# A change to a kernel

A Trainium2 kernel in raw Bass. Each change is traced through the code before it is run; then its result is given, and at the end why.

## The inputs

From the reference program:

~~~python
D_MODEL = 1024
BATCH = 1
SEQ = 512
DEPTH = 1
CTX_LEN = 256
GRID_W = 64
N_MIXERS = 2
EPS = 1e-6
N_MOD = 6
HG_EXPAND = 128
HG_HEADS = D_MODEL // HG_EXPAND
HG_DV = D_MODEL // HG_HEADS
HG_CHUNK = 64
N_HG_PROJ = 5
POOL_WINDOWS = (2, 4, 8, 16)
POOL_GROUPS = len(POOL_WINDOWS)
POOL_GDIM = D_MODEL // POOL_GROUPS
N_EXPERTS = 16
N_EXPERT_GROUPS = 4
EXPERTS_PER_GROUP = N_EXPERTS // N_EXPERT_GROUPS
TOP_K = 2
D_EXPERT = 256
DEPTH_2 = 2
CHUNK = 64
N_CONV_LAYERS = (DEPTH_2 + 1) // 2
N_GDN_LAYERS = DEPTH_2 // 2
CONV_WIDTH = 3
GDN_HEADS = 8
GDN_HEAD_DIM = D_MODEL // GDN_HEADS
GDN_QK_DIM = GDN_HEADS * GDN_HEAD_DIM
GDN_V_DIM = GDN_HEADS * GDN_HEAD_DIM
GDN_CONV_WIDTH = 4
GDN_IN_DIM = 2 * GDN_QK_DIM + 2 * GDN_V_DIM + 2 * GDN_HEADS
N_GROUPS = 8
EXPERTS_PER_GROUP_2 = 8
N_EXPERTS_2 = N_GROUPS * EXPERTS_PER_GROUP_2
D_EXPERT_2 = D_MODEL // 4
D_SHARED = D_MODEL // 2
MOE_BLOCK = 128
NORM_EPS = 1e-6
_drawn_inputs = setup_inputs
def setup_inputs(seed=0):
    out = dict(first_inputs(seed))
    for name, value in second_inputs(seed + 1).items():
        if name != "x":
            out[name + "_2"] = value
    return out
def setup_inputs(seed=0):
    import zlib
    import numpy as np
    out = dict(_drawn_inputs(seed))
    spreads = {}
    factors = {'ctx': 27.267,
     'c_ctx': 6.793,
     'hg_lb_bwd': 2.975,
     'gdn_norm_w_2': 14.11,
     'moe_group_b_2': 5.052,
     'moe_expert_b_2': 5.57,
     'hg_lb_fwd': 4.157}
    for name, (base, spread) in spreads.items():
        noise = np.random.default_rng([zlib.crc32(name.encode()), seed]).standard_normal(out[name].shape)
        drawn = base * np.exp(spread * noise) if base else spread * noise
        out[name] = __import__('jax').numpy.asarray(drawn.astype(out[name].dtype))
    for name, factor in factors.items():
        out[name] = (out[name] * factor).astype(out[name].dtype)
    return out
~~~

## The kernel

This version passes the check below. Parts that the changes do not touch are left out, as marked.

~~~python
F = 1024
NTOK = 512
NCTX = 256
EPS = 1e-6
class Dry:
    def __getattr__(self, name):
        return lambda *a, **k: self
    def __enter__(self):
        return self
    def __exit__(self, *a):
        return False
    def __gt__(self, other):
        return self
class Line:
    def __init__(self, name, sem, marks):
        self.name, self.sem, self.marks = name, sem, marks
    def begin(self, e):
        self.e, self.n, self.passed = e, 0, {}
    def mark(self, *label):
        self.n += 1
        if label:
            self.marks[label] = (self.sem, self.n)
        return self.sem, 1
    def here(self):
        return (self.sem, self.n)
    def end(self, name):
        self.marks["end", name, self.name] = self.here()
    def wait_ge(self, *marks):
        for m in marks:
            if m is not None and m[1] > self.passed.get(m[0], 0):
                self.e.wait_ge(m[0], m[1])
                self.passed[m[0]] = m[1]
    def skip(self, before):
        if before:
            self.e.wait_ge(self.sem, before)
        if self.n > before:
            self.e.sem_inc(self.sem, self.n - before)
class Arrive:
    def __init__(self, sem, marks):
        self.sem, self.marks, self.n = sem, marks, 0
    def next(self, *label):
        self.n += 1
        if label:
            self.marks[label] = (self.sem, 16 * self.n)
        return self.sem, 16
    def skip(self, e, before):
        if before:
            e.wait_ge(self.sem, 16 * before)
        if self.n > before:
            e.sem_inc(self.sem, 16 * (self.n - before))
class Turn:
    def __init__(self, which, held):
        self.which, self.held, self.n = list(which), held, 0
    def take(self, done):
        i = self.which[self.n % len(self.which)]
        self.n += 1
        before, self.held[i] = self.held.get(i), done
        return i, before
def program(nc, I, out):
    import concourse.bass as bass
    from concourse import mybir
    from contextlib import ExitStack
    f32 = mybir.dt.float32
    f32r = mybir.dt.float32r
    bf16 = mybir.dt.bfloat16
    i32 = mybir.dt.int32
    ACT = mybir.ActivationFunctionType
    ALU = mybir.AluOpType
    AX = mybir.AxisListType.X
    ctx = ExitStack()
    ctx.__enter__()
    def sb(name, shape, dt=f32):
        return ctx.enter_context(nc.sbuf_tensor(name, shape, dt))
    def sem(name):
        return ctx.enter_context(nc.semaphore(name))
    RINGN = 8
    second = {}
    AR0 = RINGN * 2048
    for at_, n in ((2048, 2 * 2048), (6 * 2048 + 1024, 1024), (AR0 + 30976, 1024), (2 * 2048, 2 * 2048), (4 * 2048, 4 * 2048), (AR0 + 23040, 2048), (AR0 + 29184, 512), *((AR0 + o, 4096) for o in (6144, 8192, 12288, 16384, 18432, 20480, 27136)),
                   *((AR0 + o, 6144) for o in (0, 17408, 23552))):
        with nc.sbuf_tensor(f"before{at_}", [128, at_], f32):
            with nc.sbuf_tensor(f"second{at_}", [128, n], f32r) as second[at_]:
                pass
    ring = sb("ring", [128, RINGN * 2048])
    ar = sb("arena", [128, 32256])
    ident, ones, triS, b64 = (sb(n, [128, 128]) for n in ("ident", "ones", "triS", "b64"))
    trib, onesb = (sb(n, [128, 128], bf16) for n in ("trib", "onesb"))
    mf = sb("mf", [128, 128])
    mfi, mbi = sb("mfi", [128, 128], i32), sb("mbi", [128, 128], i32)
    mbc, mbsc, idc = (sb(n, [128, 64]) for n in ("mbc", "mbsc", "idc"))
    levc = [sb(f"lev{n}", [128, 64]) for n in (8, 16, 32, 64)]
    smask = sb("smask", [128, 768])
    iota = sb("iota", [128, 128])
    thr = sb("thr", [128, 24])
    epsc = sb("epsc", [128, 2])
    tok1 = sb("tok1", [128, 4])
    tile128 = sb("tile128", [128, 4])
    wrt = sb("wrt", [128, 584])
    cols = sb("cols", [128, 512])
    sc = sb("sc", [128, 24])
    mod1 = sb("mod1", [128, 96])
    mod2 = sb("mod2", [128, 96])
    nrm = sb("nrm", [128, 64])
    small = sb("small", [128, 256])
    lbc = sb("lbc", [128, 80])
    vec = sb("vec", [128, 432])
    spare = sb("spare", [128, 3072])
    PS = ctx.enter_context(nc.psum_tensor("PS", [128, 8, 512], f32))
    def view(off, *shape):
        n = 1
        for s in shape:
            n *= s
        v = ar[:, off:off + n]
        if len(shape) == 1:
            return v
        names = "abcd"[:len(shape)]
        return v.rearrange(f"p ({' '.join(names)}) -> p {' '.join(names)}", **dict(zip(names, shape)))
    def part(off):
        return second[AR0 + off][:, :].rearrange("p (k n) -> p k n", k=8)
    def bc(a, *shape):
        return a.to_broadcast([a.shape[0], *shape])
    marks, bank_of, slot_of, pair_of = {}, {}, {}, {}
    state = {}
# ... lines 124 to 132 stand in the diff
    def at(*label):
        m = marks.get(label)
        if m is None and not state["dry"]:
            raise KeyError(label)
        return m
    def fresh(dry):
        state.clear()
        state["dry"] = dry
        state["slots"], state["banks"], state["pairs"] = {}, {}, {}
        state["ring"] = {i: Arrive(s, marks) for i, s in enumerate(d_ring + d_more)}
        state["d"] = {n: Arrive(s, marks) for n, s in d_sem.items()}
        state["comb"] = [Arrive(s, marks) for s in d_comb]
        state["over"] = [[Arrive(s, marks) for s in row] for row in d_over]
    def D(name):
        return state["d"][name]
    def banks(*which):
        return Turn(which, state["banks"])
    def slots(*which):
        return Turn(which, state["slots"])
    def meet(line, name):
        line.wait_ge(*(at("end", name, o) for o in ("pe", "ve", "ac", "gp") if o != line.name), line.here())
    def bank(*label):
        return PS[:, bank_of.get(label, 0), :]
    def take(turn, *label, done=None):
        bank_of[label], before = turn.take(done or ("ev", *label))
        if before:
            P.wait_ge(at(*before))
        return PS[:, bank_of[label], :]
    def mm(o, l, r, st, sp):
        return P.e.matmul(o, l, r, start=st, stop=sp)
    def mm3(o, l, r, st, sp):
        mm(o, l[0], r[0], st, False)
        mm(o, l[1], r[0], False, False)
        return mm(o, l[0], r[1], False, sp)
    def tr(o, i):
        return P.e.transpose(o, i, ident[:, :])
    def act(o, i, f, *label, **kw):
        A.wait_ge(A.here())
        A.e.activation(o, i, f, **kw).then_inc(*A.mark(*label))
    def tables():
        A.e.preload_act_table_set("natural_log_exp_and_others")
    def tt(o, a, b, op, *label):
        V.wait_ge(V.here())
        V.e.tensor_tensor(o, a, b, op).then_inc(*V.mark(*label))
    def ts(o, a, s1, s2, op0, op1, *label):
        V.wait_ge(V.here())
        if s2 is None:
            V.e.tensor_scalar(o, a, s1, None, op0).then_inc(*V.mark(*label))
        else:
            V.e.tensor_scalar(o, a, s1, s2, op0, op1).then_inc(*V.mark(*label))
    def stt(o, a, s, b, op0, op1, *label):
        V.wait_ge(V.here())
        V.e.scalar_tensor_tensor(o, a, s, b, op0, op1).then_inc(*V.mark(*label))
    def red(o, a, op, *label):
        V.wait_ge(V.here())
        V.e.tensor_reduce(o, a, AX, op).then_inc(*V.mark(*label))
    def cp(o, a, *label):
        V.wait_ge(V.here())
        V.e.tensor_copy(o, a).then_inc(*V.mark(*label))
    def recip(o, a, *label):
        V.wait_ge(V.here())
        V.e.reciprocal(o, a).then_inc(*V.mark(*label))
    def gtt(o, a, b, op, *label):
        G.wait_ge(G.here())
        G.e.tensor_tensor(o, a, b, op).then_inc(*G.mark(*label))
    def gcp(o, a, *label):
        G.wait_ge(G.here())
        G.e.tensor_copy(o, a).then_inc(*G.mark(*label))
    def fill(o, v, *label):
        G.wait_ge(G.here())
        G.e.memset(o, v).then_inc(*G.mark(*label))
    def sel(o, i, pattern, base, cm, *label, op=ALU.is_ge, fillv=0.0):
# ... lines 205 to 211 stand in the diff
        a = ring[:, s * 2048:s * 2048 + n] if s < RINGN else spare[:, 0:n] if s == SPARE else view(EXTRA[s], n)
        return a.rearrange("p (k n) -> p k n", k=k)
    def load(turn, src, k, done, *label, n=2048):
        slot_of[label], before = turn.take(done)
        if before:
            S.wait_ge(at(*before))
        S.e.dma_start(unit(*label, k=k, n=n), src).then_inc(*state["ring"][slot_of[label]].next("ld", *label))
    def cols_of(w, c0):
        return w[:, c0:c0 + 256].rearrange("(k p) n -> p k n", p=128)
    def load2(turn, src, *label):
        load(turn, src, 8, ("lo", *label), *label)
    def pair(*label):
        i = pair_of.get(label, 0)
        return [second[4 * 2048][:, (2 * i + j) * 2048:(2 * i + j + 1) * 2048].rearrange("p (k n) -> p k n", k=8) for j in range(2)]
    def high(done, *label):
        pair_of[label], before = state["pairs"]["turn"].take(done)
        A.wait_ge(at("ld", *label), at(*before) if before else None)
        act(pair(*label)[0], unit(*label), ACT.Copy, "hi", *label)
    def low(*label):
        hi, lo = pair(*label)
        V.wait_ge(at("ld", *label), at("hi", *label))
        tt(lo, unit(*label), hi.bitcast(f32), ALU.subtract, "lo", *label)
    def low_half(f, *label):
        hi, lo = pair(*label)
        c = slice(4 * f, 4 * f + 4)
        V.wait_ge(at("ld", *label), at("hi", *label))
        tt(lo[:, c, :], unit(*label)[:, c, :], hi[:, c, :].bitcast(f32), ALU.subtract, *(("lo", *label) if f else ()))
    def rsqrt(s, n, *label):
        act(s, s, ACT.Ln, scale=1.0 / n, bias=epsc[:, 0:1])
        act(s, s, ACT.Exp, *label, scale=-0.5)
    crep = [view(15104 + 256 * i, 8, 32) for i in range(2)]
    stage = view(16384, 4, 128)
    xl = view(20480, 4, F)
    xc = view(24576, 2, F)
    rows = lambda v: v.rearrange("(r p) -> r p", p=128)
    BM, N1, N2, LF, LB, CC = 0, 48, 56, 64, 80, 96
    STAGED = ((0, BM, rows(I["b_mod"][0])), (0, N1, rows(I["norm1_g"][0])), (0, N2, rows(I["norm2_g"][0])),
              (0, LF, I["hg_lb_fwd"].rearrange("a (r p) -> (a r) p", p=128)),
              (0, LB, I["hg_lb_bwd"].rearrange("a (r p) -> (a r) p", p=128)),
              (0, CC, rows(I["c"][0])), (0, CC + 8, rows(I["c_ctx"])), (0, CC + 16, rows(I["c_2"][0])),
              (1, 0, I["ada_b_2"].rearrange("a (r p) -> (a r) p", p=128)),
              (1, 96, I["conv_w_2"][0].rearrange("a (r p) -> (a r) p", p=128)),
              (2, 0, I["gdn_conv_w_2"][0].rearrange("a (r p) -> (a r) p", p=128)),
              (3, 0, I["norm_w_2"].rearrange("a b (r p) -> (a b r) p", p=128)),
              (3, 64, rows(I["final_g"])), (3, 72, rows(I["gdn_norm_w_2"][0])))
    colA, colB, colC, colD = (cols[:, j * 128:(j + 1) * 128] for j in range(4))
    ROWV, PLACE, ROWS = {}, {}, []
    place = 0
    for name, src in (("gnorm", I["hg_gnorm"][0]), ("rb", I["router_b"]),
                      ("gb0", I["moe_group_b_2"][0]), ("eb0", I["moe_expert_b_2"][0]),
                      ("gb1", I["moe_group_b_2"][1]), ("eb1", I["moe_expert_b_2"][1]),
                      ("alog", I["gdn_a_log_2"][0]), ("dt", I["gdn_dt_bias_2"][0])):
        n = src.shape[0]
        ROWV[name] = vec[:, place:place + n]
        PLACE[name] = place
        ROWS.append((ROWV[name], src))
        place += n
    mrows = [view(15616 + 256 * i, 256) for i in range(2)]
    m1 = mod1[:, :].rearrange("p (f v) -> p f v", v=2)
    m2 = [mod2[:, 48 * i:48 * i + 48] for i in range(2)]
    rs = small[:, 64:80]
    ABS1 = small[:, 0:48]
    hT = view(0, 8, 768)
    nd, la, lbm, lt, lb = (lbc[:, 16 * i:16 * i + 16] for i in range(5))
    y_ds = {ne: nc.dram_tensor(f"y_d{ne}", ((ne + nov) * c_, F), f32, kind="Internal").ap()
            for ne, c_, nov in ((16, 64, 16),)}
    xn_d = nc.dram_tensor("xn_d", (NTOK, F), f32, kind="Internal").ap()
    x_d = nc.dram_tensor("x_d", (NTOK, F), f32, kind="Internal").ap()
    ALL = range(8)
    mb, mbs, *lev = (view(256 + 128 * i, 128) for i in range(6))
    mfull = view(1280, 128)
    ioti = view(0, 128).bitcast(i32)
    def blockmask(o, b):
        v = o[:, :].rearrange("p (j b) -> p j b", b=b)
        sel(v, ones[:, :].rearrange("p (j b) -> p j b", b=b), [[-b, 128 // b], [0, b]], 0, 1)
        sel(v, v, [[b, 128 // b], [0, b]], b - 1, -1)
    def consts_gp():
        fill(ident[:, :], 0.0)
        fill(ones[:, :], 1.0)
# ... lines 291 to 329 left out
    def mod_pe(n):
        which = MODS[n // 24][1]
        w, g, r = unit("mod", n, k=2), n // 4, n % 4
        b = PS[:, 3, 0:256]
        P.wait_ge(at("ld", "mod", n), at("crep"), at("ev", "mod", g - 1) if r == 0 and g else None)
# ... lines 335 to 358 left out
    def first_sp():
        S.e.dma_start(xc, I["ctx"][0].rearrange("(t p) d -> p t d", p=128)).then_inc(*D("xc").next("ld", "xc"))
        S.e.dma_start(xl, I["x"][0].rearrange("(t p) d -> p t d", p=128)).then_inc(*D("xl").next("ld", "xl"))
        S.wait_ge(at("stage0"))
        for j, r, src in STAGED:
            S.e.dma_start(stage[r:r + src.shape[0], j, :], src).then_inc(*D("stage").next("ld", "stage"))
        turn = slots(*range(8))
        for n in range(8):
            mod_sp(n, turn)
        S.wait_ge(at("ld", "mod", 6))
        load2(slots(1), cols_of(w_in, F), "v", 0)
        S.wait_ge(at("ld", "mod", 7))
        turn = slots(2, 3, 17, 18)
# ... lines 372 to 374 left out
        for o, src in ROWS:
            S.e.dma_start(o, src.partition_broadcast(128)).then_inc(*D("rows").next("ld", "rows"))
    def first_pe():
        turn = state["all"] = banks(0, 1, 2, 4, 5, 6, 7)
        b = take(turn, "cols")
        P.wait_ge(at("ident"), at("ld", "stage"))
# ... lines 381 to 423 left out
    def first_ac():
# ... lines 425 to 428 left out
        A.wait_ge(at("ld", "xc"), at("ld", "xl"), at("eps"))
# ... lines 430 to 450 left out
        turn = slots(1, 0)
# ... lines 452 to 454 left out
        turn = state["all"]
# ... lines 456 to 534 left out
    def value_gp():
# ... lines 536 to 538 left out
        for ne, c_, p in ((16, 64, 128),):
            o = y_ds[ne][ne * c_:, :]
            G.e.dma_start(o.rearrange("(t p) d -> p t d", p=p), bc(zrow[0:p].unsqueeze(1), o.shape[0] // p, F)).then_inc(*D("zero").next("zero"))
# ... lines 542 to 567 left out
    def half_sp(key, h, done):
        c0 = {"q": 0, 0: 2 * F, 1: 3 * F}[key] + 128 * h
        S.wait_ge(at(*done))
        S.e.dma_start(hraw[key], w_in[:, c0:c0 + 128].rearrange("(k p) n -> p k n", p=128)).then_inc(*D(f"z{key}" if key != "q" else "zq").next("ld", "h", key, h))
# ... lines 572 to 576 left out
    def hgrn_sp():
# ... lines 578 to 581 left out
        turn = slots(0, 4)
# ... lines 583 to 585 left out
        for it in range(16):
            if it == 14:
                state["slots"].update({s_: ("ps", "z", 15) for s_ in (1, 2, 3)})
# ... lines 589 to 622 left out
        turn = state["body"]
# ... lines 624 to 670 left out
        for it in range(16):
# ... lines 672 to 693 left out
    def split_ac(key, it, slot):
# ... lines 695 to 700 left out
        A.wait_ge(at("ld", "h", key, h), at("ps", "z", it - 1) if key != "q" and it else None)
# ... lines 702 to 741 left out
    def output_ac(it):
        hc = slice(128 * (it // 2), 128 * (it // 2) + 128)
        A.wait_ge(at("ps", "o", it), at("zero"))
# ... lines 745 to 756 left out
        for it in range(16):
# ... lines 758 to 779 left out
    def split_ve(key, it, slot):
        h = it // 2
        label = ("hq", h) if key == "q" else ("h", it)
        V.wait_ge(at("ld", "h", key, h), at("hi", *label))
# ... lines 784 to 838 left out
        before = None
# ... lines 840 to 870 left out
        for it in range(16):
# ... lines 872 to 900 left out
        for it in range(16):
# ... lines 902 to 974 left out
    ab_d = nc.dram_tensor("ab_d", (3, 2, F), f32, kind="Internal").ap()
# ... lines 976 to 981 left out
    def gate_sp():
        turn = slots(0, 1)
# ... lines 984 to 986 left out
        S.wait_ge(at("ps", "g", 3, 1))
        S.e.dma_start(x, I["x"][0].rearrange("(t p) d -> p t d", p=128)).then_inc(*D("x").next("ld", "x"))
        turn = slots(2, 3, 0)
# ... lines 990 to 1001 left out
        turn = state["all"]
# ... lines 1003 to 1019 left out
    def gate_ve():
# ... lines 1021 to 1026 left out
        V.wait_ge(at("hs"), at("ld", "rows"))
# ... lines 1028 to 1047 left out
        V.wait_ge(at("ld", "x"), at("ev", "g1row", 1))
# ... lines 1049 to 1083 left out
    def gate_gp():
# ... lines 1085 to 1088 left out
        for i, a in enumerate((ABS1[:, 32:48], abn[0][1], abn[1][1])):
            G.e.dma_start(ab_d[i].rearrange("s (k p) -> p s k", p=128), a.rearrange("p (s k) -> p s k", k=8),
                          allow_slow_non_contiguous=True).then_inc(*D("ab_d").next("ab_d"))
        G.wait_ge(at("ab_d"))
        for i, a in enumerate(abm):
            G.e.dma_start(a.rearrange("p (s k) -> p s k", k=8), ab_d[i].rearrange("s (p k) -> p s k", p=128),
                          allow_slow_non_contiguous=True).then_inc(*D("abp").next("ld", "abp"))
# ... lines 1096 to 1173 left out
    def add_rows_ve(proj, name, m):
        for t in range(4):
# ... lines 1176 to 1183 left out
            V.wait_ge(at("sq", name, t))
# ... lines 1185 to 1189 left out
    def add_rows_ac(proj, name, m):
        for t in range(4):
# ... lines 1192 to 1196 left out
            rsqrt(rs[:, t:t + 1], F, "sq", name, t)
# ... lines 1198 to 1200 left out
    class Moe:
        def __init__(self, i, before, NE, ab_, weights, shared, gate_col, router):
# ... lines 1203 to 1208 left out
            self.NP = self.NS + (0 if i else 4)
# ... lines 1210 to 1249 left out
            return o
    MO = [Moe(0, "h", 16, abm[0], (I["moe_w_gate"][0], I["moe_w_up"][0], I["moe_w_down"][0]), None, m1[:, 40:48, 0], [I["router_w"]])]
    for i in range(2):
        MO.append(Moe(i + 1, "cg"[i], 64, abm[i + 1], (I["moe_w_gate_2"][i], I["moe_w_up_2"][i], I["moe_w_down_2"][i]),
                      (I["shared_w_gate_2"][i], I["shared_w_up_2"][i], I["shared_w_down_2"][i]), gts[i][1],
                      [I["moe_group_w_2"][i], I["moe_expert_w_2"][i], I["shared_gate_w_2"][i]]))
    def maybe(line, cond, body, *arrivals):
        n0, passed, a0 = line.n, dict(line.passed), [a.n for a in arrivals]
        with line.e.If(cond):
            body()
        with line.e.Else():
            line.skip(n0)
            for a, b in zip(arrivals, a0):
                a.skip(line.e, b)
        line.passed = passed
    def count_of(m, line):
        line.wait_ge(at("ei", m.i))
        return line.e.value_load(m.nvi[0:1, 0:1], min_val=0, max_val=m.NOV)
    def overflow(m, line, count, body, *arrivals):
        def rest(j):
            body(m.NS + j)
            if j + 1 < m.NV:
                maybe(line, count > m.G_ * (j + 1), lambda: rest(j + 1), *arrivals)
        j0 = m.NP - m.NS
        maybe(line, count > m.G_ * j0, lambda: rest(j0), *arrivals)
    def router_sp(m):
        if m.i:
            S.wait_ge(at("ps", "L", m.i - 1))
        c = 0
        for src in m.router:
            n = src.shape[1]
            S.e.dma_start(m.wr[:, :, c:c + n], src.rearrange("(p k) n -> p k n", p=128), allow_slow_non_contiguous=True).then_inc(*D(f"router{m.i}").next("router", m.i))
            c += n
    def moe_load(m, turn, n, ws, hs_=None):
        if n >= m.NS:
            extra_load(m, turn, n, ws)
            return
        for w in ws:
            for h in hs_ or range(m.G_):
                load(turn, m.weights[w][m.G_ * n + h].rearrange("(p k) n -> p k n", p=128), (8, 8, 2)[w], done_with(m, n, w), "m", m.i, n, w, h)
    def extra_load(m, turn, n, ws):
        S.wait_ge(at("ei", m.i))
        for w in ws:
            for h in range(m.G_):
                src, j = None, m.G_ * (n - m.NS) + h
                if not state["dry"]:
                    e = S.e.value_load(m.eii[0:1, j:j + 1], min_val=0, max_val=m.NE - 1)
                    src = m.weights[w][bass.ds(e, 1)].rearrange("a (p k) n -> p (a k) n", p=128)
                load(turn, src, (8, 8, 2)[w], done_with(m, n, w), "m", m.i, n, w, h)
    def done_with(m, n, w):
        return ("ps", "down", m.i, n) if w == 2 else ("ps", "gu", m.i, n, w)
    def moe_load_more(m, turn, n, count):
        apart = {(0, 0): 8, (0, 1): 11, (1, 0): 13} if m.shared and n == m.NS else {}
        if apart:
            state["slots"][13] = ("ps", "sd", m.i, 3, 1)
        for w in range(3):
            for h in range(m.G_):
                j = m.G_ * (n - m.NS) + h
                wt, k = m.weights[w], (8, 8, 2)[w]
                mine = slots(apart[w, h]) if (w, h) in apart else turn
                arrive = state["ring"][mine.which[mine.n % len(mine.which)]]
                def fetch():
                    src = None
                    if not state["dry"]:
                        e = S.e.value_load(m.eii[0:1, j:j + 1], min_val=0, max_val=m.NE - 1)
                        src = wt[bass.ds(e, 1)].rearrange("a (p k) n -> p (a k) n", p=128)
                    load(mine, src, k, done_with(m, n, w), "m", m.i, n, w, h)
                if h:
                    maybe(S, count > j, fetch, arrive)
                else:
                    fetch()
    SIDE = (1, 2, 1, 2, 2, 1, 2, 1, 0, 2, 2, 2, 2)
    def side_steps(n):
        return SIDE[n] if n < len(SIDE) else 0
    def piece_sp(m, q):
        p, w, h = q // 4, q // 2 % 2, q % 2
        src = m.shared[w][:, 256 * p:256 * p + 256].rearrange("(p h k) n -> p h k n", h=2, k=4)[:, h]
        load(slots(15 + h), src, 4, ("ps", "sh", m.i, p, w, h), "sh", m.i, p, w, h, n=1024)
    def shared_down_sp(m, j):
# ... lines 1329 to 1334 stand in the diff
        expert_sp(m, slots(12), 0, 0, 0)
        expert_sp(m, slots(13), 0, 0, 1)
        for w, h in ((0, 2), (0, 3), (1, 0), (1, 1)):
            expert_sp(m, turn, 0, w, h)
        for q in range(2):
            piece_sp(m, q)
        for n, w, h in ((0, 1, 2), (0, 1, 3), (1, 0, 0), (1, 0, 1)):
            expert_sp(m, turn, n, w, h)
        S.wait_ge(at("xn_d", m.i), at("ps", "h2T", m.i, 3, 1))
# ... lines 1344 to 1353 stand in the diff
        else:
            state["slots"][20] = m.after
            moe_load(m, turn, 0, (0, 1))
            moe_load(m, turn, 1, (0, 1))
            state["slots"].update({8: m.after, 9: None, 10: None, 17: ("ps", "L", m.i), 18: ("ps", "L", m.i)})
            S.wait_ge(at("xn_d", m.i), at("ps", "h2T", m.i, 3, 1))
            moe_load(m, slots(9, 10), 0, (2,))
            S.wait_ge(at("xg", m.i, 0))
            moe_load(m, slots(17, 18), 2, (0,))
            moe_load(m, slots(8), 2, (1,), (0,))
            moe_load(m, turn, 2, (1,), (1,))
        for n in range(m.NP):
            if m.shared and 2 <= n <= 5:
                piece_sp(m, n + 2)
            if m.shared and n in (6, 8):
                if n == 6:
                    state["slots"][11] = ("tokf2", m.i)
                else:
# ... lines 1372 to 1384 stand in the diff
                S.wait_ge(at("x", "m2", t))
                S.e.dma_start(out[0, t * 128:(t + 1) * 128, :], x[:, t, :]).then_inc(*D("out").next("out"))
        elif m.shared:
            S.wait_ge(at("ps", "cm", m.i, m.NB - 1, 3, 1))
        else:
            S.wait_ge(at("comb", m.i, 7))
    def turn_pe(m, n):
        turn = state["units"]
        ba, bb = take(turn, "ta", m.i, n), take(turn, "tb", m.i, n)
        P.wait_ge(at("xg", m.i, n))
        for k in range(8):
            i = tr((ba, bb)[k // 4][:, (k % 4) * 128:(k % 4) * 128 + 128], XG[n % 2][:, k * 128:(k + 1) * 128])
        i.then_inc(*P.mark("ps", "turn", m.i, n))
    def gate_up_pe(m, n, between=None):
        turn = state["units"]
        b2 = take(turn, "gu", m.i, n, 0), take(turn, "gu", m.i, n, 1)
        P.wait_ge(at("ev", "ta", m.i, n), at("ev", "tb", m.i, n))
        for w, b in enumerate(b2):
            P.wait_ge(*(at("ld", "m", m.i, n, w, h) for h in range(m.G_)))
            us = [unit("m", m.i, n, w, h) for h in range(m.G_)]
            for k in range(8):
                for h in range(m.G_):
                    i = mm(b[m.hs2[h], 0:256], XGT[n % 2][:, k, m.C * h:m.C * h + m.W], us[h][:, k, :], k == 0, k == 7)
            i.then_inc(*P.mark("ps", "gu", m.i, n, w))
            if between and w == 0:
                next(between, None)
    def hidden_pe(m, n):
        b = take(state["units"], "hid", m.i, n)
        P.wait_ge(at("ev", "gu", m.i, n, 1))
        for f in range(2):
            i = tr(b[:, f * 128:(f + 1) * 128], AA[n % 2][:, f * 128:(f + 1) * 128])
        i.then_inc(*P.mark("ps", "hid", m.i, n))
    def down_pe(m, n):
        turn = state["units"]
        b2 = take(turn, "down", m.i, n, 0), take(turn, "down", m.i, n, 1)
        P.wait_ge(at("ev", "hid", m.i, n), *(at("ld", "m", m.i, n, 2, h) for h in range(m.G_)))
        us = [unit("m", m.i, n, 2, h, k=2) for h in range(m.G_)]
        for f, b in enumerate(b2):
            for k in range(2):
                for h in range(m.G_):
                    i = mm(b[m.hs2[h], :], AT[n % 2][:, k, m.hs2[h]], us[h][:, k, f * 512:(f + 1) * 512], k == 0, k == 1)
            i.then_inc(*P.mark(*(("ps", "down", m.i, n) if f else ("ps", "down0", m.i, n))))
    def combine_pe(m, n):
        P.wait_ge(at("W", m.i, n), at("ev", "down", m.i, n, 1))
        for t in range(4):
            for f in range(2):
                b = take(state["units"], "cm", m.i, n, t, f)
                for j in range(2):
                    i = mm(b, WT[:, 128 * t:128 * t + 128], YP[j][:, 512 * f:512 * f + 512], j == 0, j == 1)
                i.then_inc(*P.mark("ps", "cm", m.i, n, t, f))
    def shared_pe(m):
        turn = state["side"]
        for p in range(2):
            for w in range(2):
                b2 = [take(turn, "sh", m.i, p, w, f) for f in range(2)]
                for h in range(2):
                    u = unit("sh", m.i, p, w, h, k=4, n=1024)
                    P.wait_ge(at("ld", "sh", m.i, p, w, h))
                    for f, b in enumerate(b2):
                        for k in range(4):
                            P.wait_ge(at("h2", m.i, 4 * h + k))
                            i = mm(b, u[:, k, f * 128:(f + 1) * 128], H2T[:, 4 * h + k, :], h + k == 0, h == 1 and k == 3)
                        if f:
                            i.then_inc(*P.mark("ps", "sh", m.i, p, w, h))
                        yield
        for t in range(4):
            for n in range(2):
                b = take(turn, "sd", m.i, t, n)
                P.wait_ge(at("ld", "sd", m.i, 0), at("ld", "sd", m.i, 1), at("ev", "sh", m.i, 1, 1, 1))
                for k in range(4):
                    i = mm(b, SHA[:, k, t * 128:(t + 1) * 128], unit("sd", m.i, k // 2, k=2)[:, k % 2, n * 512:(n + 1) * 512], k == 0, k == 3)
                i.then_inc(*P.mark("ps", "sd", m.i, t, n))
                yield
    BB = [view(o, 8, 128) for o in (24576, 23552, 23552)]
    def prep_pe(m):
        b = take(state["all"], "crow", m.i)
        P.wait_ge(at("bb", m.i), at("router", m.i))
        for k in range(8):
            i = mm(b[:, 0:m.NR], BB[m.i][:, k, :], m.wr[:, k, :], k == 0, k == 7)
        i.then_inc(*P.mark("ps", "crow", m.i))
    def prep_ve(m, step):
        if step == 0:
            V.wait_ge(at("ld", "abp"))
# ... lines 1468 to 1522 left out
    def moe_pe(m):
# ... lines 1524 to 1555 left out
        for n in range(m.NP):
# ... lines 1557 to 1564 left out
            if m.shared is None and n + 1 < m.NP:
# ... lines 1566 to 1568 left out
            if m.shared and n + 1 < m.NP:
                turn_pe(m, n + 1)
            if m.shared and n == m.NP - 1:
# ... lines 1572 to 1583 left out
        if m.shared is None:
            hidden_pe(m, m.NP - 1)
        down_pe(m, m.NP - 1)
# ... lines 1587 to 1793 left out
            big = RTX[:, 1024:1024 + 8 * NTH].rearrange("p (e n) -> p e n", n=NTH)
            tt(big, bc(f8(pp).unsqueeze(2), 8, NTH), bc(m.th.unsqueeze(1), 8, NTH), ALU.is_ge)
            red(f8(bb), big, ALU.add)
            stt(pp, bb, -float(m.C), pp, ALU.mult, ALU.add)
            ts(ff, bb, 1.0, None, ALU.min, None)
            stt(oo, bb, float(NE - 1), oo, ALU.add, ALU.add)
            tt(oo, oo, ee, ALU.subtract)
            tt(oo, oo, ff, ALU.mult)
            tt(ee, ee, oo, ALU.add)
            if m.i == 0:
                stt(m.yi, ee, float(m.C), pp, ALU.mult, ALU.add, "yi", m.i)
            unit_of(m)
            unit_hots(m, m.NS, m.NB)
            cp(m.rr, pp)
            row_hots(m, "ohtok2", m.i)
            if m.shared:
                shares_ve(m, "share2", m.NV)
        elif step == 2:
            big = RTX[:, 0:NOV * NE].rearrange("p (j e) -> p j e", e=NE)
            V.wait_ge(at("ps", "tok2", m.i))
            if m.shared:
                share_ve(m, "share2", m.NS, m.NB)
            tt(big, bc(m.ove.unsqueeze(1), NOV, NE), bc(iota[:, 0:NOV].unsqueeze(2), NOV, NE), ALU.is_le)
            red(m.ei, big, ALU.add)
            ts(m.eii, m.ei, float(NE - 1), None, ALU.min, None)
            cp(m.nvi, m.ove[:, NE - 1:NE], "ei", m.i)
            index_ve(m, "tok2", m.NS, m.NB, "idx2")
            if m.shared:
                columns_ve(m, m.NS, m.NB)
    def h2T_ve(m, t):
        V.wait_ge(at("ps", "h2T", m.i, t, 0))
        cp(H2T[:, 0:4, t * 128:(t + 1) * 128], bank("h2T", m.i, t, 0).rearrange("p (k s) -> p k s", s=128), "ev", "h2T", m.i, t, 0)
    def moe_ve(m):
        route_ve(m)
        gates_of_ve(m, 0)
        more_places_ve(m, 0)
        more = shared_ve(m) if m.shared else iter(())
        turn_ve(m, 0)
        gates_of_ve(m, 1)
        if m.shared:
            shares_ve(m, "share", m.NS)
            columns_ve(m, 0, m.NS)
            where_ve(m, 0)
            for _ in range(4):
                next(more)
        for n in range(m.NP):
            gate_up_ve(m, n)
            for _ in range(side_steps(n)):
                next(more, None)
            if m.shared and n == 0:
                share_ve(m, "share", 0, m.NS)
            if n:
                hidden_ve(m, n - 1)
            if m.shared is None and n + 1 < m.NP:
                turn_ve(m, n + 1)
            if n:
                down_ve(m, n - 1)
            if m.shared and n + 1 < m.NP:
                turn_ve(m, n + 1)
            if m.shared and n == m.NP - 1:
                hidden_ve(m, n)
            if m.shared and n:
                combine_ve(m, n - 1)
                where_ve(m, n)
            if n < 2:
                more_places_ve(m, n + 1)
        count = count_of(m, V)
        if m.shared is None:
            hidden_ve(m, m.NP - 1)
        down_ve(m, m.NP - 1)
        def one(n):
            turn_ve(m, n)
            if m.shared:
                combine_ve(m, n - 1)
                where_ve(m, n)
            gate_up_ve(m, n)
            hidden_ve(m, n)
            down_ve(m, n)
        overflow(m, V, count, one)
# ... lines 1873 to 1879 stand in the diff
                post(t)
                if t < 2:
                    combine_ve(m, m.NB - 1, (t + 2,))
                if t and m.i == 1:
                    norm_x_ve(name, t - 1)
            if m.i == 1:
                norm_x_ve(name, 3)
            return
        def mix(t):
            V.wait_ge(at("comb", m.i, 2 * t))
            stt(XN[:, t, :], m.ybuf[2 * t], m.w12[:, t, 0:1], x[:, t, :], ALU.mult, ALU.add)
            V.wait_ge(at("comb", m.i, 2 * t + 1))
            stt(x[:, t, :], m.ybuf[2 * t + 1], m.w12[:, t, 1:2], XN[:, t, :], ALU.mult, ALU.add, "mix", m.i, t)
        def final(t):
            V.wait_ge(at("sq", "m0", t))
            stt(x[:, t, :], x[:, t, :], rs[:, t:t + 1], FROW, ALU.mult, ALU.mult, "x", "m0", t)
        V.wait_ge(at("ev", ("row", m.i), 1), at("ev", "frow", 1))
        tiles_ve(mix, final)
    def turn_ac(m, n):
        i, b = n % 2, bank("tb", m.i, n)
        A.wait_ge(at("ps", "turn", m.i, n), at("ps", "gu", m.i, n - 2, 1) if n > 1 else None)
        for k in range(4, 8):
            act(XGT[i][:, k, :], b[:, (k - 4) * 128:(k - 3) * 128], ACT.Identity, "ev", "tb", m.i, n, scale=m.ab[:, k:k + 1], bias=m.ab[:, 8 + k:9 + k])
    def gate_up_ac(m, n):
        A.wait_ge(at("ps", "gu", m.i, n, 0), at("ev", "gu", m.i, n - 2, 1) if n > 1 else None)
        act(SG[n % 2], bank("gu", m.i, n, 0)[:, 0:256], ACT.Silu, "ev", "gu", m.i, n, 0)
    def down_ac(m, n):
        if m.shared:
            for f in range(2):
                A.wait_ge(at("ps", "down" if f else "down0", m.i, n), at("ps", "cm", m.i, n - 1, 3, 1) if n else at("ev", "share", m.i), at("ev", "share2", m.i) if n >= m.NS else None)
                act(YP[0][:, 512 * f:512 * f + 512], bank("down", m.i, n, f), ACT.Copy, "hi", "y", m.i, n, f, scale=m.ws[:, n:n + 1])
            return
        A.wait_ge(at("ev", "down", m.i, n, 1))
        A.e.dma_start(m.y_d[128 * n:128 * n + 128, :], YB[n % 2]).then_inc(*D(f"y{n % 2}").next("y", m.i, n))
    def shared_ac(m):
        for p in range(2):
            for j in range(8):
                if j == 3:
                    for f in range(2):
                        A.wait_ge(at("ps", "sh", m.i, p, 0, 1), at("ps", "gu", m.i, 0, 0))
                        act(SHA[:, 2 * p + f, :], bank("sh", m.i, p, 0, f), ACT.Silu, "ev", "sh", m.i, p, 0, f)
                yield
    def h2T_ac(m, t):
        A.wait_ge(at("xn", m.before, t))
        A.e.dma_start(xn_d[128 * t:128 * t + 128, :], XN[:, t, :]).then_inc(*D(f"xn_d{m.i}").next("xn_d", m.i))
        A.wait_ge(at("ps", "h2T", m.i, t, 1))
        act(H2T[:, 4:8, t * 128:(t + 1) * 128], bank("h2T", m.i, t, 1).rearrange("p (k s) -> p k s", s=128), ACT.Copy, "ev", "h2T", m.i, t, 1)
    def moe_ac(m):
        A.wait_ge(at("ld", "abp"))
        if m.i == 0:
            A.wait_ge(at("ps", "LT", m.i, 3))
            act(m.LT[0:16, :], bank("LT", m.i)[0:16, :], ACT.Copy, "ev", "LT", m.i)
            A.wait_ge(at("ev", "L", m.i))
            act(m.L, m.L, ACT.Exp, "Le", scale=-1.0)
        else:
            A.wait_ge(at("ps", "L", m.i))
            for k in range(8):
                act(H2T[:, k, :], H2T[:, k, :], ACT.Identity, "h2", m.i, k, scale=m.ab[:, k:k + 1], bias=m.ab[:, 8 + k:9 + k])
            A.wait_ge(at("v2", m.i))
            act(m.gl, m.gl, ACT.Exp)
            act(m.sgate, m.sgate, ACT.Exp, scale=-1.0)
            act(m.v12[:, :, 1], m.v12[:, :, 1], ACT.Exp, "v2e", m.i)
        more = shared_ac(m) if m.shared else iter(())
        if m.i == 0:
            row_ac(GROW, ("row", m.i))
        turn_ac(m, 0)
        for n in range(m.NP):
            gate_up_ac(m, n)
            for _ in range(4 * (n == 0) + side_steps(n)):
                next(more, None)
            if n == m.NP - 1:
                for _ in more:
                    pass
                tables()
            if m.shared is None and n + 1 < m.NP:
                turn_ac(m, n + 1)
            if n:
                down_ac(m, n - 1)
            if m.shared and n + 1 < m.NP:
# ... lines 1959 to 1964 left out
        down_ac(m, m.NP - 1)
# ... lines 1966 to 1970 left out
        overflow(m, A, count, one, D("y0"), D("y1"))
        name = f"m{m.i}"
        def first(t):
            A.wait_ge(at("ev", "cm", m.i, m.NB - 1, t, 1) if m.shared else at("mix", m.i, t))
            square(x[:, t, :] if m.i == 0 else XN[:, t, :], t, "sq", name, t)
# ... lines 1976 to 1984 left out
    def gather_gp(m, n):
        d = D(f"xg{n % 2}") if n < m.NP else state["over"][m.i][n - m.NS]
# ... lines 1987 to 1991 left out
    def moe_gp(m):
# ... lines 1993 to 1999 left out
        for n in range(m.NP):
# ... lines 2001 to 2008 left out
        if m.shared:
            fill(RTY[:, 0:1], 0.0, "passed", m.i)
            for t in range(4):
                G.wait_ge(at("ev", ("row", m.i), 1), at("ev", "cm", m.i, m.NB - 1, t, 1))
                gtt(YG[t], XN[:, t, :], GROW, ALU.mult, "yg", m.i, t)
# ... lines 2014 to 2035 left out
    def conv_sp():
        turn = slots(0, 1, 2, 3)
# ... lines 2038 to 2041 left out
        state["slots"].update({s: ("ps", "co", 3, 1) for s in (4, 5, 6, 7)})
    def conv_pe():
        turn = state["all"]
# ... lines 2045 to 2168 left out
    def gates_first_pe():
        turn = state["all"]
# ... lines 2171 to 2177 left out
        P.wait_ge(at("ld", "wba"), at("wba0"))
# ... lines 2179 to 2185 left out
        turn = state["all"]
# ... lines 2187 to 2239 left out
    def gates_first_ac():
        A.wait_ge(at("x", "m1", 3))
        A.e.dma_start(x_d.rearrange("(t p) d -> p t d", p=128), x).then_inc(*D("x_d").next("x_d"))
# ... lines 2243 to 2294 left out
    def heads_sp():
        for j, (s, h) in enumerate(GW):
            S.wait_ge(at("lo", "gw", j - 2) if j > 1 else at(*state["slots"][0]))
            c0 = F * s + 128 * h
            S.e.dma_start(graw[j % 2], wi[:, c0:c0 + 128].rearrange("(k p) n -> p k n", p=128)).then_inc(*D(f"z{j % 2}").next("ld", "gw", j))
# ... lines 2300 to 2346 left out
        turn, T = state["sol"], Ts[i % 2]
# ... lines 2348 to 2415 left out
    def low_unit(j):
        hi, lo = gparts[j % 2]
        V.wait_ge(at("ld", "gw", j), at("hi", "gw", j))
# ... lines 2419 to 2506 left out
    def high_unit(j):
        A.wait_ge(at("ld", "gw", j), at("ps", "pre", j - 2) if j > 1 else at(*state["before gdn"][j]))
        act(gparts[j % 2][0], graw[j % 2], ACT.Copy, "hi", "gw", j)
    def units_ac():
        def taken(j):
# ... lines 2512 to 2514 left out
            if s == 3:
                A.wait_ge(at("x_d"))
# ... lines 2517 to 2625 left out
    def chunks_pe():
# ... lines 2627 to 2652 left out
        state["banks"].update({0: ("vn", 7, 0), 1: ("vn", 7, 1), 2: ("ev", "rc", 7, 0), 3: ("ev", "rc", 7, 1), 4: ("s", 7, 0), 5: ("s", 7, 0), 6: ("s", 7, 1), 7: ("s", 7, 1)})
        turn = state["all"] = banks(4, 5, 6, 7, 0, 1, 2, 3)
# ... lines 2655 to 2686 left out
    def chunks_ve():
# ... lines 2688 to 2725 left out
        V.wait_ge(at("ld", "x2"))
# ... lines 2727 to 2759 left out
    def gdn_sp():
        S.e.dma_start(WBA[:, :, 0:16], wi[:, 4096:4112].rearrange("(k p) n -> p k n", p=128), allow_slow_non_contiguous=True).then_inc(*D("wba").next("ld", "wba"))
# ... lines 2762 to 2766 left out
        S.wait_ge(*(at("end", "heads", o) for o in ("pe", "ve", "ac", "gp")))
        state["slots"][3] = None
        turn = slots(3, 0)
        for u in range(1, 4):
            load2(turn, cols_of(w_out, 256 * u), "go", u)
        S.wait_ge(at("lo", "oT2", 1, 3))
        S.e.dma_start(x, x_d.rearrange("(t p) d -> p t d", p=128)).then_inc(*D("x2").next("ld", "x2"))
        state["slots"].update({s_: ("ps", "rc", 7, 1) for s_ in (1, 2)})
        state["slots"].update({s_: ("ps", "go", 3, 1) for s_ in (4, 5, 6, 7)})
    def sync(e):
        S.begin(e)
# ... lines 2778 to 2782 left out
        state["slots"].update({s: ("ps", "wo", 3, 1) for s in (4, 5, 6, 7)})
# ... lines 2784 to 2813 left out
    def scalar(e):
# ... lines 2815 to 2826 left out
        e.wait_ge(d_sem["out"], 16 * D("out").n)
# ... lines 2828 to 2871 left out
~~~

## The check

Each version is built for the chip and then run in the instruction-level simulator with its race detector on. The run must end, and the outputs must be finite and agree with the reference within bounds. A version can fail by a data race, a semaphore race, a deadlock, NaN or inf, wrong values, a read of memory that it has not written, or a refusal by the build. The simulator fills memory that was never written with NaN and refuses most reads of bytes that still belong to an earlier tile.

## Change 1, to the kernel above

~~~diff
--- before.py
+++ after.py
@@ -124,9 +124,9 @@
     P, V, A, G = (Line(n, sem(n + "_done"), marks) for n in ("pe", "ve", "ac", "gp"))
     S = Line("sp", None, marks)
     d_ring = [sem(f"d_ring{i}") for i in range(8)]
-    d_more = [sem(f"d_more{i}") for i in range(13)]
+    d_more = [sem(f"d_more{i}") for i in range(15)]
     names_of_loads = ("xc", "xl", "stage", "rows", "z0", "z1", "zq", "x", "wba", "x2", "router0", "router1", "router2",
-                      "xn_d0", "xn_d1", "xn_d2", "y0", "y1", "xg0", "xg1", "xg2", "x_d", "out", "zero", "ab_d", "abp")
+                      "xn_d0", "xn_d1", "xn_d2", "y0", "y1", "xg0", "xg1", "xg2", "x_d", "out", "zero", "ab_d", "abp", "away1", "away2", "back1", "back2")
     d_sem = {n: sem("d_" + n) for n in names_of_loads}
     d_comb = [sem(f"d_comb{i}") for i in range(8)]
     d_over = [[sem(f"d_over{j}_{i}") for i in range(n)] for j, n in enumerate((8, 8, 8))]
@@ -205,7 +205,7 @@
         G.wait_ge(G.here())
         G.e.affine_select(out=o, in_=i, pattern=pattern, compare_op=op, fill=fillv,
                           base=base, channel_multiplier=cm).then_inc(*G.mark(*label))
-    EXTRA = {8: 14336, 9: 4096, 10: 6144, 11: 29768, 12: 23040, 13: 27136, 14: 25088, 15: 14336, 16: 15360, 17: 8192, 18: 10240, 20: 17408}
+    EXTRA = {8: 14336, 9: 4096, 10: 6144, 11: 29768, 12: 23040, 13: 27136, 14: 25088, 15: 14336, 16: 15360, 17: 8192, 18: 10240, 20: 17408, 21: 0, 22: 2048}
     SPARE = 19
     def unit(*label, k=8, n=2048):
         s = slot_of.get(label, 0)
@@ -1329,6 +1329,9 @@
         load(slots((11, 8)[j]), m.shared[2][256 * j:256 * j + 256, :].rearrange("(k p) n -> p k n", p=128), 2, ("ps", "sd", m.i, 3, 1), "sd", m.i, j)
     def expert_sp(m, turn, n, w, h):
         load(turn, m.weights[w][m.G_ * n + h].rearrange("(p k) n -> p k n", p=128), 8, done_with(m, n, w), "m", m.i, n, w, h)
+    def x_away_sp(m):
+        S.e.dma_start(x_d.rearrange("(t p) d -> p t d", p=128), x).then_inc(*D(f"away{m.i}").next("away", m.i))
+        state["slots"].update({21: ("away", m.i), 22: ("away", m.i)})
     def begin_sp(m, turn):
         free = ("ps", "cv", 11, 1) if m.i == 1 else ("ps", "rc", 7, 1)
         state["slots"].update({12: free, 13: free, 20: ("lo", "y2", 7) if m.i == 1 else m.after, 14: ("sq2", m.before, 3), 15: m.after, 16: m.after, 9: None, 10: None})
@@ -1344,10 +1347,13 @@
         expert_sp(m, slots(9), 1, 0, 2)
         expert_sp(m, slots(10), 1, 0, 3)
         expert_sp(m, slots(14), 1, 1, 0)
+        x_away_sp(m)
         for q in range(2, 4):
             piece_sp(m, q)
-        for h in range(1, 4):
+        for h in range(1, 3):
             expert_sp(m, turn, 1, 1, h)
+        expert_sp(m, slots(21), 1, 1, 3)
+        moe_load(m, slots(22), 0, (2,), (0,))
     def moe_sp(m, turn):
         if m.shared:
             begin_sp(m, turn)
@@ -1372,13 +1378,18 @@
                     state["slots"][8] = ("ps", "sh", m.i, 1, 1, 1)
                 shared_down_sp(m, n // 8)
             if n > 1 or n and m.shared:
-                moe_load(m, turn, n - 1, (2,))
+                moe_load(m, turn, n - 1, (2,), (1, 2, 3) if m.shared and n == 1 else None)
             if (0 if m.shared else 1) < n < m.NP - 1:
                 moe_load(m, turn, n + 1, (0, 1))
         count = count_of(m, S)
         moe_load(m, turn, m.NP - 1, (2,))
         if m.i < 2:
             router_sp(MO[m.i + 1])
+        if m.shared:
+            S.wait_ge(at("ld", "m", m.i, m.NP - 1, 2, 3))
+            for j in range(2):
+                S.wait_ge(at(*state["slots"][21 + j]))
+                S.e.dma_start(x[:, 2 * j:2 * j + 2, :], x_d[256 * j:256 * j + 256, :].rearrange("(t p) d -> p t d", p=128)).then_inc(*D(f"back{m.i}").next("back", m.i, j))
         overflow(m, S, count, lambda n: moe_load_more(m, turn, n, count), *(state["ring"][i] for i in (*range(8), SPARE, 20, *((8, 11, 13) if m.shared else ()))))
         if m.i == 2:
             for t in range(4):
@@ -1873,7 +1884,7 @@
         if m.shared:
             name = f"m{m.i}"
             def post(t):
-                V.wait_ge(at("sq", name, t), at("yg", m.i, t))
+                V.wait_ge(at("sq", name, t), at("yg", m.i, t), at("back", m.i, t // 2))
                 stt(x[:, t, :], YG[t], rs[:, t:t + 1], x[:, t, :], ALU.mult, ALU.add, "x", name, t)
             combine_ve(m, m.NB - 1, (0, 1))
             for t in range(4):
~~~

### Trace

1. The diff, in order.
   - `d_more` goes from 13 to 15 semaphores, so `state["ring"]` covers slots 0 to 22. `names_of_loads` gains `away1`, `away2`, `back1`, `back2`.
   - `EXTRA` gains slot 21 at arena 0 and slot 22 at arena 2048, 2048 floats each.
   - `x_away_sp` copies `x` to `x_d` on `away{i}` and marks slots 21 and 22 as held by that copy.
   - `begin_sp` calls it. Expert load (1,1,3) goes to slot 21, and down load (0,2,0) to slot 22.
   - `moe_sp` loads only h = 1, 2, 3 of the n = 0 down weights at n = 1. After the last down load it brings `x` back in two halves on `back{i}`.
   - `post` adds `at("back", m.i, t // 2)`.

2. Semaphore count. Loads 8 + 15, names 26 + 4, `d_comb` 8, `d_over` 24, engine lines 4: 89 in the printed lines, below the 256 on the core, of which some are reserved. The six new ones fit. `enumerate(d_ring + d_more)` gives indices 0..22, so `state["ring"][22]` exists.

3. Place of slots 21 and 22. The definition of `x` is in a part left out. It is [128, 4, 1024], 4096 floats, the same as the two slots together. The return copy writes `x[:, 2j:2j+2, :]`, 2048 floats, which matches slot 21+j if `x` starts at arena 0. The printed lines cannot confirm that start.

4. Does the copy away read a finished `x`? Before it, SP does `S.wait_ge(at("xn_d", m.i), at("ps", "h2T", m.i, 3, 1))`. The `xn_d` copies are issued after `A.wait_ge(at("xn", m.before, t))` for all four t, and the label `("xn_d", m.i)` holds the count of the last one, 64. The normalised rows are presumably formed from the updated `x` on Vector, though those lines are left out. Nothing printed contradicts the order.

5. Can weights overwrite `x` before the copy has read it? Both slots hold `("away", m.i)`. `load` takes the slot and does `S.wait_ge(at(*before))`, value 16 of a semaphore with only one DMA. The full increment means the copy is done. This hazard is closed.

6. `x_d` itself. `away1` writes it, the two `back1` copies read it, and then `gates_first_ac` writes it after `A.wait_ge(at("x", "m1", 3))`. That mark is made by `post(3)`, which waits for `back` at its full count. `away2` comes after the `x2` read, on which Vector waits with `at("ld", "x2")` before later work. Does a return copy read `x_d` before the copy away landed? SP waited on `away` at 16 before loading slot 21, so no.

7. Ring order. The overflow arrivals name slots 0..7, SPARE and 20, which suggests a turn of ten; its creation is left out. `begin_sp` now puts 4 + 4 + 2 = 10 loads on the turn instead of 11. At n = 1 positions 10, 11, 12 are (0,2,1), (0,2,2), (0,2,3), waiting for holders (0,0,2), (0,0,3), (0,1,0), released by `("ps", "gu", i, 0, 0)` and `(…, 0, 1)`. Those need only loads already issued. Positions 13..20 carry expert unit 2. Position 20 waits for `("ps", "down", i, 0)`, whose weights are in slot 22 and positions 10..12. In the middle, at n = 7, twelve loads go out: four down loads of unit 6, then eight of unit 8. The last waits for the load ten back, (6,2,1), released by down 6, whose inputs are loaded. At the last, `moe_load(m, turn, NP - 1, (2,))` waits for `("ps", "gu", i, NP - 1, 0)` and `(…, NP - 1, 1)`, whose loads are already issued. No cycle shows under this turn length.

8. Consumers of the moved loads. `gate_up_pe` at n = 1 waits for `at("ld", "m", m.i, 1, 1, h)` for every h and takes its view from `slot_of`, so slot 21 is followed. `down_pe` at n = 0 waits for all four h and uses `k=2`; slot 22 is viewed the same way. The change at n = 1, `(1, 2, 3) if m.shared and n == 1 else None`, neither drops nor doubles a load.

9. When may the return copies write? `state["slots"][21]` is then `("ps", "gu", i, 1, 1)`, and `state["slots"][22]` is `("ps", "down", i, 0)`. Each is the last Tensor read of its slot. SP also waits on the arrival of (NP-1, 2, 3). No overflow load uses slots 21 or 22, and the return copies stand outside any `If`. So the bytes are free when written.

10. Values on `back{i}`. `Arrive.next` counts one semaphore for both copies:
    - j = 0: increment 16, mark `("back", i, 0)` = (back, 16).
    - j = 1: increment 16, mark `("back", i, 1)` = (back, 32).
    Is there anything between them that makes the second wait for the first? Only `S.wait_ge(at(*state["slots"][22]))`, a Tensor mark for down 0, long past by that point. No wait on `back` at 16 exists on SP. Both copies are in flight together.

11. The reader. `post(0)` and `post(1)` run `V.wait_ge(..., at("back", m.i, 0))`, a real wait for 16, then read and rewrite `x[:, 0, :]` and `x[:, 1, :]`. `post(2)` and `post(3)` wait for 32. The waits for sq and yg do not depend on the return copies, so they order nothing here. The Trainium skill, under "Why a DMA increments its semaphore by 16 and not by 1", states that two DMAs in flight sharing one semaphore can meet the lower threshold with completions of the later one, before the earlier has landed. It also says that completion on one issuing queue is not FIFO. Thus 16 may be made of, say, 9 increments from copy 0 and 7 from copy 1. The wait for 16 does not identify copy 0.

12. Is this a pattern the kernel uses elsewhere and so perhaps harmless? In the printed lines, shared semaphores with several copies in flight carry one label whose value is the final count (`"stage"`, `"rows"`, `"abp"`, `"xn_d"`), or `"out"` is waited at `16 * n`. Where parts must be told apart, separate semaphores appear (`d_comb` with eight, `d_over` per unit). A ring slot's next load first waits for the user of the previous one. The new intermediate wait on `back` has no such guard.

13. Operand legality of the new copies: SBUF to DRAM and DRAM to SBUF on SP, float32 on both sides, [128, 2, 1024] matching `x_d[256j:256j+256]` rearranged with p = 128. Rows end at 512 for j = 1. These are ordinary copies.

14. Weighing. The build should succeed, and slot reuse and ring order look sound. The first fault expected is at `post(0)` of the layer with i = 1: the wait for `back1` at 16 can be satisfied by increments of either return copy. The same missing order also exposes the read of `x`, but the ambiguous wait is its cause and is met at the semaphore. It is present on every schedule, since nothing orders the copies. The forecast is a semaphore race.

Verdict before the run: it fails with a semaphore race (chance of passing: 7 in 100).

### Result

The version failed with a semaphore race.

~~~text
SemaphoreRace: DVE (I-26034) waits for semaphore $155 d_back1 >= 16, which can be met by SP (I-1526) (incremented it to 16) and also by SP (I-1527) (incremented it to 32): on hardware the wait may pass after either.
~~~

## Trying a fix

Step 11 found it: `post(0)` waits for `d_back1` at 16; I-1526 and I-1527, likely the return copies j = 0 and j = 1, can each meet it. The repair can make each half's arrival identifiable; one semaphore per half does so and keeps both copies in flight, in both shared layers.

~~~diff
--- before.py
+++ after.py
@@ -127,5 +127,5 @@
     d_more = [sem(f"d_more{i}") for i in range(15)]
     names_of_loads = ("xc", "xl", "stage", "rows", "z0", "z1", "zq", "x", "wba", "x2", "router0", "router1", "router2",
-                      "xn_d0", "xn_d1", "xn_d2", "y0", "y1", "xg0", "xg1", "xg2", "x_d", "out", "zero", "ab_d", "abp", "away1", "away2", "back1", "back2")
+                      "xn_d0", "xn_d1", "xn_d2", "y0", "y1", "xg0", "xg1", "xg2", "x_d", "out", "zero", "ab_d", "abp", "away1", "away2", "back1_0", "back1_1", "back2_0", "back2_1")
     d_sem = {n: sem("d_" + n) for n in names_of_loads}
     d_comb = [sem(f"d_comb{i}") for i in range(8)]
@@ -1390,5 +1390,5 @@
             for j in range(2):
                 S.wait_ge(at(*state["slots"][21 + j]))
-                S.e.dma_start(x[:, 2 * j:2 * j + 2, :], x_d[256 * j:256 * j + 256, :].rearrange("(t p) d -> p t d", p=128)).then_inc(*D(f"back{m.i}").next("back", m.i, j))
+                S.e.dma_start(x[:, 2 * j:2 * j + 2, :], x_d[256 * j:256 * j + 256, :].rearrange("(t p) d -> p t d", p=128)).then_inc(*D(f"back{m.i}_{j}").next("back", m.i, j))
         overflow(m, S, count, lambda n: moe_load_more(m, turn, n, count), *(state["ring"][i] for i in (*range(8), SPARE, 20, *((8, 11, 13) if m.shared else ()))))
         if m.i == 2:
~~~

Each mark `("back", m.i, j)` becomes 16 on a semaphore that only one copy raises, so each wait in `post` names its own half. Two more semaphores make 91 in the printed lines, below the 256 on the core, of which some are reserved. `post(3)` still orders both reads of `x_d` before the later write. A second fault could hide in left-out readers of `x` or in the turn's order; the printed holders of slots 21 and 22 make that less likely. Chance of passing: 84 in 100.

The patched version passed the check.

The pass confirms that one semaphore per return copy removes the race and that no second fault showed in the check; the patched version was not run on a chip. The patch cures the fault in both layers with i = 1 and i = 2. It adds no wait between the halves, so their overlap and the whole change stay, at the price of two more semaphores. The printed lines show no other place to mend.

## Why change 1 failed

The rule is in the Trainium skill's page on DMA: a completion increment of 16 is a count of engines that finish independently, so with two DMAs in flight on one semaphore the later one's completions can fill the earlier threshold. An intermediate threshold therefore identifies no copy unless something holds the second back. Before the change these lines needed no such guard: `x` stayed in place, and `post` waited for no return copy. A chip can be harmed, since that page reports stale data from this pattern on trn2; this kernel's case on a chip is not run.

The trace in hindsight. The forecast was right. Steps 10 and 11 decided it, and they hold. Recounted: 23 + 30 + 8 + 24 + 4 = 89 semaphores in step 2, and 4 + 4 + 2 = 10 turn loads in step 7. Step 3 (where `x` starts), step 4 (who forms the normalised rows) and step 7 (a turn of ten slots) rested on left-out lines. The patched version keeps those parts and passed, so the simulator had no objection to slots 21 and 22, the copy away or the load order. The exposed read of `x` that step 14 adds has the same cause, and the patch closes it too.

To carry over. When a change splits one DMA into parts that are waited for separately, check that each part in flight has its own semaphore, or that the second is issued only after the first has been waited for in full.
